# A change to a kernel

A Trainium2 kernel in raw Bass. Each change is traced through the code before it is run; then its result is given, and at the end why.

## The inputs

From the reference program:

~~~python
D_MODEL = 1024
BATCH = 1
SEQ = 256
DEPTH = 2
GRID_W = 64
CTX_LEN = 256
N_MIXERS = 3
MIX_CONV = 0
MIX_ATTN = 1
MIX_MLSTM = 2
NORM_EPS = 1e-6
FFN_HIDDEN = 2816
CONV_WIDTH = 3
ATTN_HEAD_DIM = 128
ATTN_Q_HEADS = D_MODEL // ATTN_HEAD_DIM
ATTN_KV_HEADS = 2
ATTN_GROUP = ATTN_Q_HEADS // ATTN_KV_HEADS
ATTN_Q_DIM = ATTN_Q_HEADS * ATTN_HEAD_DIM
ATTN_KV_DIM = ATTN_KV_HEADS * ATTN_HEAD_DIM
ATTN_QKV_DIM = ATTN_Q_DIM + 2 * ATTN_KV_DIM
Q_BLOCK = 128
ROPE_THETA = 10000.0
MLSTM_HEADS = 4
MLSTM_DV = D_MODEL // MLSTM_HEADS
MLSTM_DK = MLSTM_DV // 2
MLSTM_CHUNK = 64
MLSTM_KD = MLSTM_HEADS * MLSTM_DK
MLSTM_N_GATES = 4 * MLSTM_HEADS
MLSTM_KVG_DIM = MLSTM_KD + D_MODEL + MLSTM_N_GATES
MLSTM_IN_DIM = MLSTM_KVG_DIM + MLSTM_KD + D_MODEL
N_MEM = 256
D_MIX = D_MODEL
SB_HEADS = 8
SB_HEAD_DIM = (D_MIX // 2) // SB_HEADS
SB_WIDTH = SB_HEADS * SB_HEAD_DIM
SB_BLOCK = 128
RET_HEADS = 4
RET_HEAD_DIM = (D_MIX // 2) // RET_HEADS
RET_WIDTH = RET_HEADS * RET_HEAD_DIM
def setup_inputs(seed=0):
    out = dict(first_inputs(seed))
    for name, value in second_inputs(seed + 1).items():
        if name != "x":
            out[name + "_2"] = value
    return out
def setup_inputs(seed=0):
    import zlib
    import numpy as np
    out = dict(_drawn_inputs(seed))
    spreads = {}
    factors = {'attn_q_g': 6.551,
     'attn_k_g': 6.704,
     'mix_norm_2': 3.548,
     'sb_norm_2': 4.801,
     'ret_norm_2': 5.603,
     'xa_norm_2': 8.0,
     'mem_norm_2': 7.642,
     'peer_norm_2': 8.139,
     'final_norm_2': 32.161}
    for name, (base, spread) in spreads.items():
        noise = np.random.default_rng([zlib.crc32(name.encode()), seed]).standard_normal(out[name].shape)
        drawn = base * np.exp(spread * noise) if base else spread * noise
        out[name] = jnp.asarray(drawn.astype(out[name].dtype))
    for name, factor in factors.items():
        out[name] = (out[name] * factor).astype(out[name].dtype)
    return out
~~~

## The kernel

This version passes the check below. Parts that the changes do not touch are left out, as marked.

~~~python
from contextlib import ExitStack, contextmanager
import numpy as np
P = 128
D = 1024
KD = D // P
TOK = 256
F = 2816
KF = F // P
SLOTS = 4
MOD_UNITS = 144
MOD_TILE = [3, 0, 4, 5, 1, 6, 2, 7]
MOD_BY_PE, MOD_BY_DVE = (1, 4, 6), (0, 2, 3, 5, 7)
# ... lines 13 to 15 left out
UNIT = 1024
UNITS_1 = 4 * (2 * KF + 2 * KD * 2) + 24 + 8 + 12 + 8
UNITS_ROUTED = 28 + 8 + 8 + 16 + 8 + 16 + 4
UNITS_2 = UNITS_ROUTED + 2 * 128
# ... lines 20 to 24 left out
SBH, SBD = 8, 64
RH = 4
XH = 4
PH, PK, NK = 8, 16, 128
SPAN = 384
CTX, LAT = slice(0, TOK), slice(TOK, 2 * TOK)
ROUTING, SPREAD, TRIP = NK // 4, 4, 12
GROUPS = TOK // SPREAD
TRIPS, TRIP_GROUPS = (NK - ROUTING) // TRIP, TRIP * 2 // 3
# ... lines 34 to 40 stand in the diff
UNITS_H = 28
CONSTS = ["ident", "ones", "iota", "zeros"]
CONST_COLS = P * len(CONSTS) + 1
MIX_CONSTS = ["ones64", "tri", "causal", "turn_ret"]
MIX_COLS = P * len(MIX_CONSTS) + 2 * TOK + RH * SPAN
# ... lines 46 to 69 stand in the diff
def tile_out(c):
    return c + 1 + 2 * sum(c >= tiles.stop for tiles in QUERY_TILES)
def scores_out(u, s):
    return query_tiles(u).stop + 2 * u + s + 1
# ... lines 74 to 81 left out
    def next(self, k=1):
        self.n += k
        return self.at(self.n)
# ... lines 85 to 87 left out
def repeat(eng, trips, tallies, per):
    start = {t.name: t.n for t in tallies}
    with eng.Fori(0, trips) as i:
        for t in tallies:
            if per.get(t.name):
                t.loops.append((i, per[t.name]))
        yield i
        went = {t.name: t.n - start[t.name] for t in tallies if t.n != start[t.name]}
        wanted = {name: per.get(name) for name in went}
        assert went == wanted, (went, wanted)
    for t in tallies:
        if per.get(t.name):
            t.loops.pop()
            t.n = start[t.name] + trips * per[t.name]
def two_blocks(nc, io):
# ... lines 103 to 107 left out
    with ctx:
        def sb(name, cols, dt=f32):
# ... lines 110 to 121 left out
        vecs2 = sb("vecs2", VEC2_COLS)
        layer_vecs = sb("layer_vecs", LAYER_VECS)
        stats = sb("stats", 64)
# ... lines 125 to 127 left out
        roots_of, inverse_of, query_scale, key_scale, row_scale = rms[:, 0:4], rms[:, 4:8], rms[:, 8:10], rms[:, 10:12], rms[:, 12:14]
# ... lines 129 to 136 left out
            def take(self, name, cols, dt=f32, **dims):
                start, self.at = self.at, self.at + cols
                assert self.at <= self.end, (name, self.at - self.end)
                tile = nc.alloc_sbuf_tensor_at(name, [P, cols], dt, offset=region + 4 * start)[:, :]
                if dims:
                    (k, n), = dims.items()
                    tile = tile.rearrange(f"p ({k} t) -> p {k} t", **{k: n})
                return tile
# ... lines 145 to 151 left out
        def arena(first=0):
            return Area(arena_at + first, arena_cols - first)
# ... lines 154 to 191 left out
        x2 = area.take("x2", KD * TOK, k=KD)
        h2 = area.take("h2", KD * TOK, k=KD)
# ... lines 194 to 237 left out
        best_p = area.take("best_p", TOK, u32)
        half_u = area.take("half_u", 2 * TOK, u32, a=2)
        area.at += 2 * TOK
# ... lines 241 to 246 stand in the diff
        hot_area_rows = Area(0, HOT)
        hot_rows = hot_area_rows.take("hot_rows", 3 * SPREAD * P, f32r).rearrange("p (c q n) -> p c q n", c=3, q=SPREAD)
        hot_gated = hot_area_rows.take("hot_gated", 4 * SPREAD * P, f32r)\
# ... lines 250 to 271 left out
        after = P * len(MIX_CONSTS)
# ... lines 273 to 275 left out
        ident, ones = const("ident"), const("ones")
        ps_pairs = [ctx.enter_context(nc.psum_tensor(f"bank{n}", [P, 1024], f32)) for n in range(4)]
        ps = [ps_pairs[n // 2][:, n % 2 * 512:(n % 2 + 1) * 512] for n in range(8)]
# ... lines 279 to 291 left out
        def mod_col(layer, sub, kind, tile, stream, n=1):
# ... lines 293 to 301 left out
        raw_full = [sem(f"raw_full{s}") for s in range(SLOTS)]
        unit_used = sem("unit_used")
        for name in [
# ... lines 305 to 317 left out
            "key_scale", "tile_high", "tile_low",
# ... lines 319 to 325 left out
            "score_ready", "max_ready", "exp_ready", "prob_ready", "flipped", "flip_copied", "pv_ready", "o_copied",
            "z_ready", "z_copied", "soft_ready", "stick_in", "stick_summed", "stick_arg", "stick_exp", "broken", "broken_o",
            "ret_scored", "ret_decayed", "ret_o",
            "mixed_ready", "mean_ready", "centred",
            "best_ready", "gate_exp", "choice_ready", "choice_flipped", "picked_ready",
            "rows_ready", "hot_ready", "spread", "spread_kept", "spread_copied",
# ... lines 332 to 338 stand in the diff
        def tallies():
            return {n: Tally(n) for n in S}
        block = ctx.enter_context(nc.Block())
        @block.sync
        def _(sp):
            unit = Tally("unit_used")
            def issue(src, cols=UNIT):
                n = unit.n
                if n >= SLOTS:
                    sp.wait_ge(S["low_ready"], unit.value(1 - SLOTS))
                sp.dma_start(raw[:, n % SLOTS * UNIT:n % SLOTS * UNIT + cols], src).then_inc(raw_full[n % SLOTS], 16)
                unit.next()
            def stream(src, count, first=0):
                start = 0
                while unit.n < SLOTS and start < count:
                    issue(src[first + start])
                    start += 1
                trips = (count - start) // 8
                if trips:
                    with repeat(sp, trips, [unit], {"unit_used": 8}) as i:
                        for s in range(8):
                            issue(src[first + (i * 8 + (start + s))])
                for n in range(start + 8 * trips, count):
                    issue(src[first + n])
# ... lines 363 to 368 left out
            def mod_load(s, unit):
                sp.dma_start(mod_raw[:, s * UNIT:(s + 1) * UNIT], io["mod_w"][unit]).then_inc(mod_full[s], 16)
            sp.dma_start(vecs, io["vecs"]).then_inc(cond_loaded, 16)
            sp.dma_start(cond_row, io["cond_rows"]).then_inc(cond_loaded, 16)
            for s in range(8):
                mod_load(s, s)
            sp.dma_start(consts[:, :], io["consts"]).then_inc(x_loaded, 16)
            sp.dma_start(x1[:, :, CTX], io["ctx"]).then_inc(x_loaded, 16)
            sp.dma_start(x1[:, :, LAT], io["x"]).then_inc(x_loaded, 16)
            by_pe, by_dve = Tally("mod_used_pe"), Tally("mod_used_dve")
            by_dve.n = JUNK + len(MOD_BY_DVE)
            for s in range(8):
                if s in MOD_BY_PE:
                    sp.wait_ge(S["mod_used_pe"], by_pe.next())
                else:
                    sp.wait_ge(S["mod_used_dve"], by_dve.next())
# ... lines 385 to 387 left out
            sp.dma_start(vecs2[:, :], io["vecs2"]).then_inc(loaded, 16)
            sp.dma_start(tables_a, io["tables_a"]).then_inc(loaded, 16)
            for n in range(4):
# ... lines 391 to 393 left out
                if n == 3:
                    stream(io["qkv"], 12)
                    stream(io["attn_o"], 8)
                for half in range(2):
                    begun = SLOTS if n == half == 0 else 0
# ... lines 399 to 405 stand in the diff
                stream(io["xa_q"], 8, layer * 8)
                stream(io["xa_o"], 8, layer * 8)
                for u in range(4):
                    for c in query_tiles(u):
                        issue(io["peer_q"][layer * 16 + c])
                    issue(io["keys"][layer * 4 + u], 512)
                stream(io["experts"], NK, layer * 256)
                def acts_load(pair, slot, stored=1):
                    if stored:
                        sp.wait_ge(S[f"spilled{slot}"], spilled[slot].next(16 * stored))
                    sp.dma_start(acts_in[:, 2 * slot:2 * slot + 2, :], acts_dram[pair]).then_inc(S[f"acts_back{slot}"], 16)
# ... lines 417 to 420 left out
                sp.wait_ge(S["weighted"], weighted.next(2))
                acts_load(2, 0, 0)
                with repeat(sp, NK // 4 - 2, [unit, *spilled], {"unit_used": 4, "spilled0": 16, "spilled1": 16}) as i:
                    for n in range(4):
                        issue(io["experts"][i * 4 + (layer * 256 + (NK + 8 + n))])
                        if n % 2:
                            acts_load(i * 2 + (3 + n // 2), 1 - n // 2)
                sp.wait_ge(S["weighted"], weighted.next(NK - 6))
# ... lines 429 to 438 stand in the diff
            T = tallies()
            all_t = list(T.values())
            def low_part(slot):
                col = slice(slot * UNIT, (slot + 1) * UNIT)
                pool.wait_ge(S["high_ready"], T["high_ready"].next())
                pool.tensor_tensor(low[:, col], raw[:, col], high[:, col].bitcast(f32), ALU.subtract)\
                    .then_inc(S["low_ready"], 1)
            def low_parts(units):
                with repeat(pool, units // SLOTS, all_t, {"high_ready": SLOTS}):
                    for slot in range(SLOTS):
# ... lines 449 to 455 stand in the diff
                low_parts(UNITS_H - SLOTS)
                pool.wait_ge(S["head_ready"], T["head_ready"].next(4))
                for slot in range(SLOTS):
                    low_part(slot)
                low_parts(UNITS_POOL - UNITS_H - SLOTS)
                T["high_ready"].next(UNITS_2 - UNITS_POOL)
        @block.tensor
        def _(pe):
            T = tallies()
            all_t = list(T.values())
            unit = T["unit_used"]
            def take():
                slot = unit.n % SLOTS
                pe.wait_ge(S["low_ready"], unit.next())
                return [part[:, slot * UNIT:(slot + 1) * UNIT] for part in (high, low)]
# ... lines 471 to 500 left out
            def wait(name, k=1):
                pe.wait_ge(S[name], T[name].next(k))
            def stay_busy(n, bank):
                for _ in range(n):
                    pe.matmul(ps[bank][:, P:2 * P], ident, ones, start=True, stop=True)
            def norm_sums(sq, cols, gathered=True, alone=True):
                def add(k):
# ... lines 508 to 521 left out
            def norm_scale(cols, alone=True, late=False):
                if alone and not late:
                    stay_busy(*FILL_INVERSE)
                wait("inverted")
                for c in range((cols.stop - cols.start) // P):
                    mm = pe.matmul(ps[7][:, c * P:(c + 1) * P], inverse_of[:, c:c + 1].to_broadcast([P, P]), ident,
                                   start=True, stop=True)
                mm.then_inc(S["scale_ready"], 1)
                if alone:
                    stay_busy(*((2, 6) if late else FILL_TILE[cols.stop - cols.start]))
            def norm(sq, cols):
                norm_sums(sq, cols)
                norm_scale(cols)
# ... lines 535 to 540 left out
                    wait("normed", per_tile)
# ... lines 542 to 549 left out
                T["normed"].next(per_tile * (KD - KD // 2))
# ... lines 551 to 612 left out
                T["evacuated"].next(token_tiles)
# ... lines 614 to 731 left out
            for c in range(8):
                mm = pe.matmul(ps[4 + c // 4][:, c % 4 * P:(c % 4 + 1) * P], head_inverse[:, c:c + 1].to_broadcast([P, P]),
                               ident, start=True, stop=True)
# ... lines 735 to 741 left out
            wait("head_ready")
            turn_queries(2, 7)
            query(7)
            def last_queries():
# ... lines 746 to 748 left out
                mm.then_inc(S["head_summed"], 1)
            T["evacuated"].next(QH + KVH)
            wait("head_ready", 2)
            project_rows([ps[2 + s][:, 0:KVH * HD] for s in range(4)], pair_rows(h1_hi, h1_lo), KVH * HD, between=last_queries)
            T["evacuated"].next(4)
            wait("head_ready", 2)
# ... lines 755 to 763 left out
            whole = slice(0, TOK)
            T["squared"].next(KD)
            def layer_sums():
                wait("gathered")
                pe.wait_ge(S["squared"], T["squared"].value())
                for k in (0, KD - 1):
                    for c in range(2):
# ... lines 771 to 777 stand in the diff
                def between_first(u, first):
                    if u == 1:
                        layer_sums()
                    if u == 2:
                        norm_scale(whole, alone=False)
# ... lines 783 to 801 left out
                wait("mix_loaded", 16)
                for hd in range(SBH):
                    if hd >= 4:
                        wait("z_copied")
# ... lines 806 to 909 left out
                evacuated, split = T["evacuated"].n, T["split"].n + KD
# ... lines 911 to 913 left out
                            wait("tile_low", KD)
# ... lines 915 to 933 left out
                def hidden(e):
                    wait("gelu_done")
                    project(ps[e % 2][:, 0:TOK], h)
                def spread(g):
                    wait("hot_ready")
                    wait("spread_copied")
# ... lines 940 to 943 left out
                    mm.then_inc(S["spread"], 1)
# ... lines 945 to 947 left out
                wait("choice_ready")
                for a in (2, 0, 1):
                    for s in range(2):
                        mm = pe.transpose(ps[4 + a][:, s * P:(s + 1) * P], choice[:, a, s * P:(s + 1) * P], ident)
                    mm.then_inc(S["choice_flipped"], 1)
# ... lines 953 to 958 left out
                def output(b, first=False, last=False):
                    wait("weighted")
                    w = take()
                    for s in range(2):
                        for half in range(2):
                            mm = paired3(ps[4 + 2 * s + half][:, :],
# ... lines 965 to 973 stand in the diff
                    output(m % 2, first=(m == 0))
# ... lines 975 to 982 stand in the diff
                wait("rows_copied", 2)
                for k in range(KD):
                    flip_rows(0, k)
                wait("rows_copied")
                for k in range(KD):
                    if k == KD // 2:
                        wait("row_copied")
                    mm = flip_rows(1, k)
                    if k % 2:
# ... lines 992 to 1000 stand in the diff
            all_t = list(T.values())
            def wait(name, k=1):
                act.wait_ge(S[name], T[name].next(k))
            def refill():
# ... lines 1005 to 1010 left out
                act.activation(high[:, slot * UNIT:(slot + 1) * UNIT], raw[:, slot * UNIT:(slot + 1) * UNIT], ACT.Copy)\
                    .then_inc(S["high_ready"], 1)
            def used(k=1):
                for n in range(k):
                    wait("unit_used")
                    refill()
            T["gelu_done"].n = 2
            T["spread"].n = 2
            def square(x, sq, k, cols):
                act.activation(sq[:, k, cols], x[:, k, cols], ACT.Square).then_inc(S["squared"], 1)
# ... lines 1021 to 1036 left out
            def roots(cols):
                wait("summed")
                n = (cols.stop - cols.start) // P
                act.activation(roots_of[:, 0:n], ps[6][:, 0:n], ACT.Sqrt, bias=eps, scale=1.0 / D).then_inc(S["rooted"], 1)
            def shift(layer, sub, streams):
                wait("vectors_ready")
                for k in range(KD):
                    for cols, stream in streams:
                        wait("scaled")
                        out = h1_hi[:, k, cols] if len(streams) == 2 else h3_hi[:, k, :]
                        act.activation(out, h1[:, k, cols], ACT.Identity,
                                       bias=mod_col(layer, sub, 0, k, stream)).then_inc(S["normed"], 1)
# ... lines 1049 to 1084 left out
            def softmax_heads(items, scale, keys, out, n_out, ahead=None):
# ... lines 1086 to 1093 left out
                def exponentials(n):
                    wait("max_ready")
                    act.activation(probs[:, n % 2, 0:keys], score_bank(n)[:, 0:keys], ACT.Exp,
                                   bias=stats[:, 2 + n % 2:3 + n % 2], scale=scale(n),
                                   accum_out=stats[:, 4 + n % 2:5 + n % 2]).then_inc(S["exp_ready"], 1)
# ... lines 1099 to 1150 left out
            def heads_to_sbuf(parts, first):
                for u, (out, squared) in enumerate(parts):
# ... lines 1153 to 1155 left out
                    act.activation(by_halves(squared), bank, ACT.Square).then_inc(S["evacuated"], 1)
                    refill()
            def head_root(first, n):
                wait("head_summed")
                act.activation(head_roots[:, first:first + n], ps[6][:, first:first + n], ACT.Sqrt, bias=eps, scale=1.0 / HD)\
                    .then_inc(S["head_rooted"], 1)
# ... lines 1162 to 1169 left out
            for s in range(4):
                act.activation(av[:, s, :], ps[2 + s][:, 0:KVH * HD], ACT.Copy).then_inc(S["evacuated"], 1)
            T["evacuated"].next(14)
            softmax_heads([(h, qt) for h in range(QH) for qt in range(2)], lambda n: head_inverse[:, 8 + n:9 + n], 512,
                          lambda h, qt: ao_hi[:, h:h + 1, qt * P:(qt + 1) * P], 1)
            residual_squares(x1, squares1, LAT, 1)
# ... lines 1176 to 1182 stand in the diff
                act.dma_start(tables_m, io["tables_m"]).then_inc(S["mix_loaded"], 16)
                used(6)
                wait("mem_loaded", 16)
                squares(mem_raw, mem_squares, whole)
                used(4)
# ... lines 1188 to 1192 left out
                for c in range(4):
                    used(1)
                    wait("evacuated")
                    act.activation(r_g[:, c, :], r_g[:, c, :], ACT.Silu).then_inc(S["gate_ready"], 1)
                act.preload_act_table_set("natural_log_exp_and_others")
                for hd in range(SBH):
                    wait("z_ready")
                    act.activation(z[:, hd * SPAN:(hd + 1) * SPAN], ps[hd % 4][:, 0:SPAN], ACT.Copy, scale=SBD ** -0.5)\
                        .then_inc(S["z_copied"], 1)
                for half in range(2):
                    wait("z_copied", 4)
                    part = slice(half * 4 * SPAN, (half + 1) * 4 * SPAN)
                    act.activation(soft[:, part], z[:, part], ACT.Abs).then_inc(S["act_step"], 1)
                    wait("act_step")
                    act.activation(soft[:, part], soft[:, part], ACT.Exp, scale=-1.0).then_inc(S["act_step"], 1)
                    wait("act_step")
                    act.activation(soft[:, part], soft[:, part], ACT.Ln, bias=1.0).then_inc(S["soft_ready"], 1)
                def memory_keys(c, bank):
                    wait("unit_used")
                    act.activation(by_halves(x_k[:, c, :]), unpaired(ps[bank][:, 0:TOK]), ACT.Copy).then_inc(S["evacuated"], 1)
# ... lines 1213 to 1270 left out
                def tile_high(k):
                    wait("scaled")
                    act.activation(h2_hi[:, k, :], h2[:, k, :], ACT.Copy).then_inc(S["tile_high"], 1)
                for u in range(4):
# ... lines 1275 to 1286 left out
                    for s in range(2):
                        act.activation(scores[:, s, 4 * u:4 * u + 4, :],
                                       ps[key_bank(u) + s][:, :].rearrange("p (c k) -> p c k", c=4), ACT.Copy,
                                       scale=key_scale[:, s:s + 1])\
# ... lines 1291 to 1316 left out
                wait("best_ready")
                act.activation(choice[:, 2, :], choice[:, 2, :], ACT.Exp).then_inc(S["gate_exp"], 1)
# ... lines 1319 to 1322 left out
                for a, out in ((2, gates_of), (0, picked[:, 1, :]), (1, picked[:, 0, :])):
                    wait("choice_flipped")
                    act.activation(out, ps[4 + a][:, 0:TOK], ACT.Copy).then_inc(S["picked_ready"], 1)
                def keep_spread(g, first):
                    wait("spread")
                    sums = ps_pairs[1 + g % 2][:, :].rearrange("p (q n a) -> p a n q", q=SPREAD, a=2)
                    act.activation(weight_of[:, :, bass.ds(first, SPREAD)], sums[:, 0], ACT.Copy).then_inc(S["spread_kept"], 1)
# ... lines 1330 to 1339 left out
                with repeat(act, TRIPS - 1, all_t, {"unit_used": TRIP, "gelu_done": TRIP, "spread": TRIP_GROUPS,
                                                    "spilled0": 4 * TRIP, "spilled1": 4 * TRIP}) as i:
                    trip(i)
                trip(TRIPS - 1, last=True)
                for n in range(2):
                    T[f"spilled{n}"].next(16)
# ... lines 1346 to 1352 stand in the diff
                    act.activation(y_rows[:, 0, half * 512:(half + 1) * 512], ps[4 + half][:, :], ACT.Copy)\
                        .then_inc(S["rows_copied"], 1)
                wait("unit_used")
                act.activation(y_rows[:, 1, 0:512], ps[6][:, :], ACT.Copy).then_inc(S["rows_copied"], 1)
                refill()
                for b in range(4):
                    T["residual_added"].next()
# ... lines 1360 to 1370 stand in the diff
            all_t = list(T.values())
            def wait(name, k=1):
                dve.wait_ge(S[name], T[name].next(k))
            def mark(ins):
                ins.then_inc(S["dve_step"], 1)
                T["dve_step"].next()
            def settle():
                dve.wait_ge(S["dve_step"], T["dve_step"].value())
            def hold():
                dve.memset(idle[:, 13:14], 0.0)
            def invert(n):
                wait("rooted")
                dve.reciprocal(inverse_of[:, 0:n], roots_of[:, 0:n]).then_inc(S["inverted"], 1)
            def norm(x, h, cols, gains, done, split=None, inverted=False, last_low=False, kept_low=False):
                if not inverted:
                    invert((cols.stop - cols.start) // P)
                if kept_low:
                    low_parts(1)
                wait("scale_ready")
                for k in range(KD):
                    if last_low and k == 1:
                        low_parts(1)
                    for c, g in gains(k):
                        dve.scalar_tensor_tensor(out=h[:, k, c], in0=x[:, k, c], scalar=g,
                                                 in1=ps[7][:, c.start - cols.start:c.stop - cols.start],
                                                 op0=ALU.mult, op1=ALU.mult).then_inc(S[done], 1)
                    if split and k >= 1:
                        split(k - 1)
                if split:
                    split(KD - 1)
# ... lines 1401 to 1410 left out
            def low_parts(units):
                for _ in range(units):
                    slot = T["high_ready"].n % SLOTS
                    col = slice(slot * UNIT, (slot + 1) * UNIT)
                    wait("high_ready")
                    lower(low[:, col], raw[:, col], high[:, col]).then_inc(S["low_ready"], 1)
# ... lines 1417 to 1489 left out
            def late_sum(slot, u, stream):
                dve.wait_ge(S["late_used"], T["late_used"].next())
                dve.tensor_tensor_reduce(out=late_junk,
                                         in0=late_raw[:, (2 * slot + u) * UNIT:(2 * slot + u + 1) * UNIT], in1=cond_rows[:, stream, :],
                                         scale=1.0, scalar=0.0, op0=ALU.mult, op1=ALU.add,
                                         accum_out=mod_sums[:, 0, 2 * u + stream:2 * u + stream + 1])\
# ... lines 1496 to 1513 left out
                    dve.tensor_copy(by_halves(x2[:, o, :]), total).then_inc(S["residual_added"], 1)
# ... lines 1515 to 1554 left out
            for half in range(2):
                c = 16 * half
                units = list(enumerate(MOD_BY_DVE))
                for turn in ([[(u, s, stream) for u, s in units] for stream in range(2)] if half == 0 else
# ... lines 1559 to 1561 left out
                    for u, s, stream in turn:
# ... lines 1563 to 1565 left out
                        dve.tensor_tensor_reduce(out=mod_junk[:, n * UNIT:(n + 1) * UNIT],
                                                 in0=mod_raw[:, s * UNIT:(s + 1) * UNIT], in1=cond_rows[:, stream, :],
                                                 scale=1.0, scalar=0.0, op0=ALU.mult, op1=ALU.add,
                                                 accum_out=mod_sums[:, half, 2 * u + stream:2 * u + stream + 1])\
# ... lines 1570 to 1596 left out
            def modulated(layer, sub, cols, streams, **first):
                def split(k):
# ... lines 1599 to 1673 left out
                dve.tensor_tensor(part, part, tmp, ALU.add).then_inc(S["head_ready"], 1)
# ... lines 1675 to 1680 left out
                dve.tensor_tensor(part, part, tmp, ALU.add).then_inc(S["head_ready"], 1)
# ... lines 1682 to 1699 left out
            wait("head_rooted")
# ... lines 1701 to 1713 left out
            assert T["high_ready"].n == UNITS_1 + SLOTS
            whole = slice(0, TOK)
            def plain(x, parts, first, h=h2):
                def split(k):
                    wait("normed")
# ... lines 1719 to 1726 stand in the diff
                mark(dve.reciprocal(row_scale, roots_of[:, 0:2]))
                wait("scale_ready")
                mark(dve.tensor_copy(inverse_tile, ps[7][:, 0:TOK]))
# ... lines 1730 to 1748 left out
                wait("rooted")
                dve.reciprocal(inverse_of[:, 0:2], roots_of[:, 0:2]).then_inc(S["inverted"], 1)
                for c in range(4):
                    scaled_tile(r_qk[:, 4 + c, :], c)
                wait("scale_ready")
# ... lines 1754 to 1788 left out
                        dve.tensor_tensor(diag(soft, hd), diag(soft, hd), mask, ALU.mult).then_inc(S["stick_in"], 1)
# ... lines 1790 to 1796 left out
                    dve.tensor_tensor(stick[:, col], ps[hd % 4][:, 0:SPAN], z[:, col], ALU.add).then_inc(S["stick_arg"], 1)
# ... lines 1798 to 1862 left out
                    dve.wait_ge(S["evacuated"], T["evacuated"].at(evacuated + tile_out(c)))
                    lower(by_halves(p_q_lo[:, c, :]), unpaired(ps[c % 4][:, 0:TOK]), by_halves(p_q_hi[:, c, :]))\
                        .then_inc(S["split"], 1)
                def tile_low(k):
                    wait("tile_high")
                    lower(h2_lo[:, k, :], h2[:, k, :], h2_hi[:, k, :]).then_inc(S["tile_low"], 1)
                def best_16(values, src, where, groups, between=None):
                    step = iter(range(5))
                    def end():
# ... lines 1872 to 1982 left out
                    dve.tensor_tensor(out, sums[:, 1], out, ALU.add).then_inc(S["spread_copied"], 1)
                    T["spread_copied"].next()
                hold()
                with repeat(dve, TRIPS, all_t, {"spread": TRIP_GROUPS, "hot_ready": TRIP_GROUPS, "rows_ready": TRIP_GROUPS,
                                                "spread_kept": TRIP_GROUPS, "spread_copied": TRIP_GROUPS}) as i:
                    for e in range(TRIP):
# ... lines 1989 to 1994 left out
                        if e % 3 < 2:
                            wait("hot_ready")
                def weigh(m, j):
                    if m % 2 == 0:
                        wait(f"acts_back{m // 2 % 2}", 16)
                    b = m % 2
                    for out in (weighed_hi[:, b, :], weighed[:, b, :]):
                        mark(dve.tensor_tensor(out, acts_in[:, m % 4, :], weight_of[:, j, :], ALU.mult))
                    settle()
                    lower(weighed_lo[:, b, :], weighed[:, b, :], weighed_hi[:, b, :]).then_inc(S["weighted"], 1)
                dve.wait_ge(S["spread_copied"], T["spread_copied"].value(2))
# ... lines 2006 to 2008 left out
                dve.wait_ge(S["low_ready"], T["high_ready"].value())
                hold()
                with repeat(dve, NK // 4 - 1, all_t, {"unit_used": 4, "dve_step": 8, "high_ready": 4,
                                                      "acts_back0": 16, "acts_back1": 16}) as i:
                    for m in range(4):
# ... lines 2014 to 2031 stand in the diff
                                      x2[:, 2 * b:2 * b + 2, :], ALU.add).then_inc(S["residual_added"], 1)
                    own_residual(1)
                    if b:
                        next_tiles(b - 1)
                next_tiles(3)
                wait("squared", 3)
# ... lines 2038 to 2041 left out
                mark(dve.tensor_tensor(squares0[:, 0, :], squares0[:, 0, :], squares0[:, 1, :], ALU.add))
                wait("squared")
                settle()
                mark(dve.tensor_tensor(squares0[:, 0, :], squares0[:, 0, :], squares0[:, 6, :], ALU.add))
# ... lines 2046 to 2052 stand in the diff
        "ident": np.eye(P),
        "ones": np.ones((P, P)),
        "ones64": (i[:, None] // SBD == i[None, :] // SBD),
        "tri": i[:, None] >= i[None, :],
# ... lines 2057 to 2060 left out
    for name, half in (("turn_axial", 32), ("turn_ret", 64)):
# ... lines 2062 to 2100 left out
def columns(v):
    return v.reshape(-1, P).T
def features(x):
    return np.ascontiguousarray(x.T.reshape(KD, P, -1).transpose(1, 0, 2))
def kernel(**inputs):
# ... lines 2106 to 2114 left out
    experts = np.empty((2, NK, 2, P, UNIT), np.float32)
# ... lines 2116 to 2121 left out
    per_layer = [columns(np.concatenate([a[n][l] for n in
                 ("mix_norm_2", "sb_norm_2", "ret_norm_2", "xa_norm_2", "mem_norm_2", "peer_norm_2")])) for l in range(2)]
    vecs = np.concatenate([
        twice(columns(a["mod_b"])), twice(columns(a["norm_g"])), columns(a["conv_k"]), columns(a["attn_q_g"]),
        columns(a["attn_k_g"]),
        np.stack([columns(a["c"]), columns(a["c_ctx"])], axis=2).reshape(P, 16)], axis=1)
    consts, tables_a, tables_m = constant_columns()
    early, late = mod_units(a["mod_w"])
    arrays = {
# ... lines 2131 to 2137 stand in the diff
        "mem": features(a["mem_2"][0]),
        "cond_rows": np.concatenate([a["c"].reshape(1, D), a["c_ctx"].reshape(1, D)], axis=1),
        "mod_w": early,
# ... lines 2141 to 2159 left out
        "experts": ordered.reshape(512, P, UNIT),
    }
    nc = bacc.Bacc("TRN2", target_bir_lowering=False, num_devices=1, dynamic_dma_scratch_size=1024)
    feeds, io = {}, {}
    for name, array in arrays.items():
# ... lines 2165 to 2171 stand in the diff
~~~

## The check

Each version is built for the chip and then run in the instruction-level simulator with its race detector on. The run must end, and the outputs must be finite and agree with the reference within bounds. A version can fail by a data race, a semaphore race, a deadlock, NaN or inf, wrong values, a read of memory that it has not written, or a refusal by the build. The simulator fills memory that was never written with NaN and refuses most reads of bytes that still belong to an earlier tile. The race detector takes semaphore waits and drains, with what follows from them, as order. Queue order serves between TensorE's matmuls and transposes, except in the row-tile case below; on another engine it does not order a compute instruction's write after an earlier compute instruction's read, whatever the distance. It also counts as data races, when nothing orders them, two engines on one PSUM bank and 32-partition quadrant, reads included; two matmuls from different row tiles of one tiling mode into one bank and quadrant; and two Pool instructions in which different Q7 cores both read or both write the same 16 partitions, the cores being counted from each operand's start partition. A wait on an engine's compute instruction covers its earlier compute instructions. Most reads of SBUF or PSUM bytes last written under another tensor's name are refused, padding included.

## Change 1, to the kernel above

~~~diff
--- before.py
+++ after.py
@@ -34,7 +34,6 @@
 PAIRS = NK // 2
 UNITS_POOL = UNITS_ROUTED + NK
 FILL_SQUARES, FILL_INVERSE = {512: (5, 7), 256: (2, 7)}, (3, 7)
-FILL_END = 32
 FILL_TILE = {512: (8, 6), 256: (4, 6)}
 FILL_WEIGHED = 11
 FILL_FIRST = 5
@@ -46,24 +45,8 @@
 V_MODB, V_NORMG, V_CONVK, V_QG, V_KG, V_C = 0, 288, 384, 408, 409, 410
 VEC_COLS = 426
 LAYER_VECS = 40
-V_FINAL = 2 * LAYER_VECS
-VEC2_COLS = V_FINAL + 8
-PER_LAYER = {
-    "unit_used": UNITS_2, "mem_loaded": 16, "mix_loaded": 16, "x2_stored": 16, "x2_back": 16, "residual_added": 2 * KD + 4, "evacuated": 68,
-    "squared": 3 * KD + 2 + 4, "gathered": 4, "summed": 4, "rooted": 4, "inverted": 3, "scale_ready": 3, "normed": 4 * KD,
-    "z_ready": SBH, "z_copied": SBH, "soft_ready": 2, "stick_in": SBH, "stick_summed": SBH, "stick_arg": SBH,
-    "stick_exp": SBH, "broken": 1, "broken_o": 1,
-    "head_turned": 4, "head_ready": 4, "ret_scored": RH, "ret_decayed": RH, "ret_o": 1,
-    "head_summed": 3, "head_rooted": 2, "head_inverted": 2, "head_scaled": 2, "mean_ready": 1, "centred": 1, "mixed_ready": 1,
-    "score_ready": 2 * XH, "max_ready": 2 * XH, "exp_ready": 2 * XH, "prob_ready": 2 * XH, "flipped": 2 * XH,
-    "flip_copied": 2 * XH, "pv_ready": 2 * XH, "o_copied": 2 * XH,
-    "best_ready": 1, "gate_exp": 1, "choice_ready": 1, "choice_flipped": 3, "picked_ready": 3,
-    "rows_ready": GROUPS, "hot_ready": GROUPS, "spread": GROUPS, "spread_kept": GROUPS, "spread_copied": GROUPS,
-    "spilled0": 8 * PAIRS, "spilled1": 8 * PAIRS, "acts_back0": 8 * PAIRS, "acts_back1": 8 * PAIRS,
-    "gelu_done": NK, "weighted": NK,
-    "rows_done": 1, "rows_copied": 3, "row_copied": 1, "rows_flipped": 4, "act_step": 4 + SBH, "dve_step": 607, "high_ready": UNITS_2, "low_ready": UNITS_2,
-    "key_scale": 1, "tile_high": KD, "tile_low": KD, "split": 4 * KD + 2 * XH + 16, "gate_ready": 4, "scaled": 2 * KD,
-}
+LAYERS = 2
+VEC2_COLS = LAYERS * LAYER_VECS
 QUERY_TILES = (range(0, 5), range(5, 9), range(9, 16), range(16, 16))
 def query_tiles(u):
     return QUERY_TILES[u]
@@ -241,6 +224,10 @@
         choice = area.take("choice", 3 * TOK, a=3)
         weight_of = arena().take("weight_of", NK * TOK, j=NK)
         y_rows = arena(4096).take("y_rows", 2 * D, s=2)
+        rows_out = arena(2048).take("rows_out", 2 * D, s=2)
+        gain_rows = arena(6144).take("gain_rows", D)
+        square_rows = arena(7168).take("square_rows", 4 * 512, n=4)
+        row_parts, row_bias, row_roots, row_inverse = [stats[:, 52 + c:52 + c + n] for c, n in ((0, 4), (4, 2), (6, 2), (8, 2))]
         h2_hi = h2_area.take("h2_hi", KD * TOK, f32r, k=KD)
         h2_lo = h2_area.take("h2_lo", KD * TOK, f32r, k=KD)
         hot = Area(0, HOT).take("hot", HOT)
@@ -332,7 +319,7 @@
             "spilled0", "spilled1", "acts_back0", "acts_back1",
             "gelu_done", "weighted", "rows_done", "rows_copied", "row_copied", "rows_flipped",
             "act_step", "dve_step",
-            "out_ready", "out_stored",
+            "gain_loaded", "row_squared", "row_biased", "row_rooted", "row_inverted", "row_gained", "left_ready", "right_ready", "out_stored",
         ]:
             sem(name)
         S = sems
@@ -399,7 +386,7 @@
                     stream(io["w13"], 2 * HALF - begun, n * 2 * KF + half * 2 * HALF + begun)
                     stream_down(io["w2"][n], half)
             spilled, weighted = [Tally("spilled0"), Tally("spilled1")], Tally("weighted")
-            with repeat(sp, 2, [unit, *spilled, weighted], PER_LAYER) as layer:
+            for layer in range(LAYERS):
                 stream(io["w_in"], 28, layer * 28)
                 stream(io["xa_kv"], 16, layer * 16)
                 stream(io["w_out"], 8, layer * 8)
@@ -429,10 +416,13 @@
                 weighted.next(4)
                 acts_load(PAIRS - 1, 1, 0)
             assert unit.n == UNITS
-            stream(io["experts"], SLOTS)
-            for first, end in ((0, 4), (4, 7), (7, KD)):
-                sp.wait_ge(S["out_ready"], end)
-                sp.dma_start(io["out"][:, first:end, :], h2[:, first:end, :]).then_inc(S["out_stored"], 16)
+            sp.wait_ge(S["left_ready"], 1)
+            sp.wait_ge(S["right_ready"], 1)
+            sp.dma_start(io["out"][0], rows_out[:, 0, :]).then_inc(S["out_stored"], 16)
+            for half, ready in enumerate(("left_ready", "right_ready")):
+                sp.wait_ge(S[ready], 2)
+                sp.dma_start(io["out"][1][:, half * 512:(half + 1) * 512], rows_out[:, 1, half * 512:(half + 1) * 512])\
+                    .then_inc(S["out_stored"], 16)
             sp.wait_ge(S["out_stored"], 48)
         @block.gpsimd
         def _(pool):
@@ -449,7 +439,7 @@
                         low_part(slot)
             T["high_ready"].n = UNITS_1 + SLOTS
             T["head_ready"].n = 5
-            with repeat(pool, 2, all_t, PER_LAYER):
+            for layer in range(LAYERS):
                 pool.wait_ge(S["low_ready"], T["high_ready"].value())
                 for slot in range(SLOTS):
                     low_part(slot)
@@ -771,7 +761,7 @@
                         mm = pe.matmul(ps[6][:, c:c + 1], squares0[:, k, c * P:(c + 1) * P], ones[:, 0:1],
                                        start=(k == c == 0), stop=(k == KD - 1), skip_group_check=True)
                 mm.then_inc(S["summed"], 1)
-            with repeat(pe, 2, all_t, PER_LAYER):
+            for layer in range(LAYERS):
                 def tile_scaled(k):
                     wait("normed")
                     wait("split")
@@ -965,9 +955,10 @@
                                          [part[:, b, s * P:(s + 1) * P] for part in (weighed_hi, weighed_lo)],
                                          [part[:, half * 512:(half + 1) * 512] for part in w], first, last,
                                          skip_group_check=True)
-                        if last and s == 0:
-                            mm.then_inc(S["rows_done"], 1)
-                    mm.then_inc(unit_used, 1)
+                            if last and (layer == LAYERS - 1 or (s, half) == (0, 1)):
+                                mm.then_inc(S["rows_done"], 1)
+                    if not (last and layer == LAYERS - 1):
+                        mm.then_inc(unit_used, 1)
                 pe.wait_ge(S["gelu_done"], T["gelu_done"].value(1))
                 stay_busy(FILL_WEIGHED, 0)
                 for m in range(4):
@@ -975,8 +966,16 @@
                 with repeat(pe, NK // 4 - 2, all_t, {"unit_used": 4, "weighted": 4}):
                     for m in range(4):
                         output(m % 2)
+                wait("x2_back", 16)
+                if layer == LAYERS - 1:
+                    for s in range(2):
+                        for k in range(KD):
+                            pe.matmul(ps[4 + 2 * s + k // 4][:, k % 4 * P:(k % 4 + 1) * P], x2[:, k, s * P:(s + 1) * P], ident,
+                                      start=False, stop=False, skip_group_check=True)
                 for m in range(4):
                     output(m % 2, last=(m == 3))
+                if layer == LAYERS - 1:
+                    break
                 def flip_rows(s, k):
                     return pe.transpose(ps[k // 2][:, k % 2 * TOK + s * P:k % 2 * TOK + (s + 1) * P],
                                         y_rows[:, s, k * P:(k + 1) * P], ident)
@@ -992,9 +991,6 @@
                         mm.then_inc(S["rows_flipped"], 1)
                 T["residual_added"].next(KD // 2)
                 T["squared"].next(4)
-            stay_busy(FILL_END, 6)
-            layer_sums()
-            norm_scale(whole, alone=False)
         @block.scalar
         def _(act):
             T = tallies()
@@ -1176,7 +1172,7 @@
             act.wait_ge(loaded, 32)
             ffn(1, 2, LAT, one, (None, None), x2, squares0, (h2_hi, lambda k: vecs2[:, k:k + 1]))
             whole = slice(0, TOK)
-            with repeat(act, 2, all_t, PER_LAYER) as layer:
+            for layer in range(LAYERS):
                 used(2)
                 roots(whole)
                 act.dma_start(mem_raw, io["mem"]).then_inc(S["mem_loaded"], 16)
@@ -1346,7 +1342,12 @@
                 with repeat(act, NK // 4 - 4, all_t, {"unit_used": 4}):
                     used(4)
                 act.dma_start(x2, x2_dram).then_inc(S["x2_back"], 16)
+                if layer == LAYERS - 1:
+                    act.dma_start(gain_rows, io["final_rows"]).then_inc(S["gain_loaded"], 16)
                 act.preload_act_table_set("sqrt_and_others")
+                if layer == LAYERS - 1:
+                    used(12)
+                    break
                 used(15)
                 wait("rows_done")
                 for half in range(2):
@@ -1360,11 +1361,27 @@
                     act.wait_ge(S["residual_added"], T["residual_added"].value(2))
                     for k in (2 * b, 2 * b + 1):
                         act.activation(h2_hi[:, k, :], x2[:, k, :], ACT.Copy,
-                                       scale=vecs2[:, bass.ds(layer * LAYER_VECS + (LAYER_VECS + k), 1)])\
+                                       scale=vecs2[:, LAYER_VECS + k:LAYER_VECS + k + 1])\
                             .then_inc(S["normed"], 1)
                     act.activation(squares0[:, 2 * b:2 * b + 2, :], x2[:, 2 * b:2 * b + 2, :], ACT.Square)\
                         .then_inc(S["squared"], 1)
-            roots(whole)
+            def row_root(s):
+                wait("row_biased")
+                act.wait_ge(S["row_squared"], 2 * s + 2)
+                act.activation(row_roots[:, s:s + 1], row_parts[:, 2 * s + 1:2 * s + 2], ACT.Sqrt, bias=row_bias[:, s:s + 1],
+                               scale=1.0 / D).then_inc(S["row_rooted"], 1)
+            for s in range(2):
+                for half in range(2):
+                    wait("rows_done")
+                    n = 2 * s + half
+                    act.activation(square_rows[:, n, :], ps[4 + n][:, :], ACT.Square, accum_out=row_parts[:, n:n + 1])\
+                        .then_inc(S["row_squared"], 1)
+                row_root(s)
+            for s in range(2):
+                act.wait_ge(S["row_gained"], 2 * s + 1)
+                wait("row_inverted")
+                act.activation(rows_out[:, s, 0:512], y_rows[:, s, 0:512], ACT.Copy, scale=row_inverse[:, s:s + 1])\
+                    .then_inc(S["left_ready"], 1)
         @block.vector
         def _(dve):
             T = tallies()
@@ -1719,8 +1736,8 @@
                     lower(parts[1][:, k, :], h[:, k, :], parts[0][:, k, :]).then_inc(S["split"], 1)
                 T["scaled"].next(KD)
                 norm(x, h, whole, lambda k: [(whole, layer_vecs[:, first + k:first + k + 1])], "scaled", split)
-            with repeat(dve, 2, all_t, PER_LAYER) as layer:
-                mark(dve.tensor_copy(layer_vecs[:, :], vecs2[:, bass.ds(layer * LAYER_VECS, LAYER_VECS)]))
+            for layer in range(LAYERS):
+                mark(dve.tensor_copy(layer_vecs[:, :], vecs2[:, layer * LAYER_VECS:(layer + 1) * LAYER_VECS]))
                 settle()
                 wait("rooted")
                 dve.reciprocal(inverse_of[:, 0:2], roots_of[:, 0:2]).then_inc(S["inverted"], 1)
@@ -2014,18 +2031,22 @@
                         wait("unit_used")
                         weigh(m + 2, i * 4 + (m + 2))
                         low_parts(1)
-                for m in range(3):
+                for m in range(2):
                     wait("unit_used")
-                    if m < 2:
-                        weigh(m + 2, NK - 2 + m)
-                    low_parts(1)
+                    weigh(m + 2, NK - 2 + m)
+                    if layer < LAYERS - 1:
+                        low_parts(1)
+                if layer == LAYERS - 1:
+                    break
+                wait("unit_used")
+                low_parts(1)
                 wait("unit_used")
                 dve.tensor_copy(y_rows[:, 1, 512:D], ps[7][:, :]).then_inc(S["row_copied"], 1)
                 wait("x2_back", 16)
                 def next_tiles(b):
                     for k in (2 * b, 2 * b + 1):
                         lower_gained(k, x2[:, k, :], (h2_hi, h2_lo),
-                                     vecs2[:, bass.ds(layer * LAYER_VECS + (LAYER_VECS + k), 1)])
+                                     vecs2[:, LAYER_VECS + k:LAYER_VECS + k + 1])
                 for b in range(4):
                     wait("rows_flipped")
                     dve.tensor_tensor(x2[:, 2 * b:2 * b + 2, :], ps[b][:, :].rearrange("p (k t) -> p k t", k=2),
@@ -2046,7 +2067,31 @@
                 settle()
                 dve.memset(idle[:, 11:12], 0.0).then_inc(S["gathered"], 1)
                 low_parts(1)
-            norm(x2, h2, whole, lambda k: [(whole, vecs2[:, V_FINAL + k:V_FINAL + k + 1])], "out_ready")
+            def gained_rows(s, half):
+                n, cols = 2 * s + half, slice(half * 512, (half + 1) * 512)
+                wait("rows_done")
+                dve.tensor_tensor(y_rows[:, s, cols], ps[4 + n][:, :], gain_rows[:, cols], ALU.mult).then_inc(S["row_gained"], 1)
+            def row_bias_of(s):
+                dve.wait_ge(S["row_squared"], 2 * s + 1)
+                dve.tensor_scalar(row_bias[:, s:s + 1], row_parts[:, 2 * s:2 * s + 1], 1.0 / D, 1e-6, ALU.mult, ALU.add)\
+                    .then_inc(S["row_biased"], 1)
+            def scaled_rows_out(s):
+                wait("row_rooted")
+                dve.reciprocal(row_inverse[:, s:s + 1], row_roots[:, s:s + 1]).then_inc(S["row_inverted"], 1)
+                dve.wait_ge(S["row_gained"], 2 * s + 2)
+                dve.wait_ge(S["row_inverted"], s + 1)
+                dve.tensor_scalar(rows_out[:, s, 512:D], y_rows[:, s, 512:D], row_inverse[:, s:s + 1], None, ALU.mult)\
+                    .then_inc(S["right_ready"], 1)
+            T["rows_done"].next(LAYERS - 1)
+            dve.wait_ge(S["gain_loaded"], 16)
+            gained_rows(0, 0)
+            row_bias_of(0)
+            gained_rows(0, 1)
+            gained_rows(1, 0)
+            row_bias_of(1)
+            gained_rows(1, 1)
+            scaled_rows_out(0)
+            scaled_rows_out(1)
 def constant_columns():
     i = np.arange(P)
     one = {
@@ -2131,7 +2176,8 @@
         "consts": consts,
         "tables_a": tables_a,
         "tables_m": tables_m,
-        "vecs2": np.concatenate(per_layer + [columns(a["final_norm_2"])], axis=1),
+        "vecs2": np.concatenate(per_layer, axis=1),
+        "final_rows": np.broadcast_to(a["final_norm_2"].reshape(1, D), (P, D)),
         "vecs": vecs,
         "x": features(a["x"][0]),
         "ctx": features(a["ctx"][0]),
@@ -2165,7 +2211,7 @@
         array = np.ascontiguousarray(array)
         feeds[f"in_{name}"] = array
         io[name] = nc.dram_tensor(f"in_{name}", array.shape, mybir.dt.from_np(array.dtype), kind="ExternalInput").ap()
-    io["out"] = nc.dram_tensor("out", (P, KD, TOK), mybir.dt.float32, kind="ExternalOutput").ap()
+    io["out"] = nc.dram_tensor("out", (2, P, D), mybir.dt.float32, kind="ExternalOutput").ap()
     two_blocks(nc, io)
     got = run_bass_kernel_spmd(nc, [feeds], core_ids=[0]).results[0]["out"]
-    return np.ascontiguousarray(np.asarray(got).transpose(2, 1, 0).reshape(1, TOK, D))
+    return np.ascontiguousarray(np.asarray(got).reshape(1, TOK, D))
~~~

### Trace

1. Hunks in order.
 - `FILL_END`, `V_FINAL` and `PER_LAYER` go; `LAYERS = 2` and `VEC2_COLS` = 80 arrive.
 - New tiles are `rows_out` (arena 2048..4095), `gain_rows` (6144..7167), `square_rows` (7168..9215) and four views of `stats` columns 52..61.
 - Semaphore `out_ready` goes; `gain_loaded`, the `row_*` names, `left_ready` and `right_ready` come.
 - The layer loops on SP, Pool, PE, Act and DVE become Python loops.
 - SP loses the 4 dummy units and stores rows from `rows_out`.
 - PE waits on `x2_back`, adds x2 transposed into banks 4 to 7 in the last layer, and marks `rows_done` per bank there.
 - Act loads `gain_rows`, stops after `used(12)`, then squares and scales rows.
 - DVE stops early in the last layer, then multiplies by the gains and scales.
 - The host gains `final_rows`, and `out` becomes (2, P, D).

2. Does unrolling change any tally? `repeat` asserted `went == wanted` for each moved tally, so one iteration already advanced each by its per-layer amount. Two Python passes give the same sums. PE's new `wait("x2_back", 16)` asks for 16 in layer 0 and 32 in layer 1, and Act's DMA adds 16 each layer. The printed `.value()` reads in the layer body are of tallies that the same engine moves. The body of `Tally.at` is left out; nothing printed contradicts this.

3. Do the stream counts still close without the 4 dummy units? In the output phase Act has consumed 112 of 128 outputs when it issues `act.dma_start(x2, x2_dram)`, since layer 0 has 15 + 1 left after it. Refills run 4 ahead, so at that point units up to 116 have their high part. `used(12)` brings this to 128 exactly. Pool's `UNITS_POOL` units include the first 4 output units. DVE's 31 trips of 4 bring the low parts to 128, and the last layer then skips the 4 low parts meant for a following layer. SP's streams end at `UNITS`. All agree.

4. Can the new PE wait deadlock? PE has finished 4 + 30·4 = 124 outputs when it reaches `wait("x2_back", 16)`. Act needs 112 of them before issuing the DMA, so the wait is satisfiable. DVE weighs 2 + 124 + 2 = 128 times and needs 126 `unit_used` marks in the phase. Act needs 124. PE gives 127, omitting only the last. No wait is left short.

5. Is the x2 addition right? The stationary operand is `x2[:, k, s*P:(s+1)*P]`, [features, tokens], and the moving operand is `ident`, so the product is [tokens, features]. It goes to bank 4 + 2s + k//4, columns (k%4)·128, which matches the halves that `output` writes. `start=False` adds where the bits are set. The first output, with `first=True`, wrote all 512 columns, so the bits are set. The Trainium skill's PSUM page gives that accumulate rule. Values hold.

6. Do the new tiles overwrite live bytes? They lie inside `weight_of`, 256 columns per j: `rows_out` is j 8..15, `y_rows` 16..23, `gain_rows` 24..27, `square_rows` 28..35. The `gain_rows` DMA follows Act's 112th `unit_used` of the phase. That follows PE's wait on `weighted` and hence DVE's reads of those j. The other three are written after `rows_done`. `x2`'s offset is set by lines left out; layer 0 already holds it beside `y_rows`. `h2` is taken right after x2 and is free at the end, but whether `rows_out` lies on it cannot be shown.

7. `rows_done` numbers: layer 0 gives 1, through `(s, half) == (0, 1)`. The last layer gives 2, 3, 4, 5 for banks 4, 5, 6, 7. Act waited for 1 in layer 0, then waits for 2, 3, 4, 5. DVE sets its tally by `T["rows_done"].next(LAYERS - 1)` to 1 and then also waits for 2, 3, 4, 5. Both engines are therefore released on the same bank by the same value.

8. What orders Act and DVE on bank 4? Act runs `wait("rows_done")` (2), then `act.activation(square_rows[:, n, :], ps[4 + n][:, :], ACT.Square, ...)` with n = 0. DVE runs `dve.wait_ge(S["gain_loaded"], 16)`, `wait("rows_done")` (2), then `dve.tensor_tensor(y_rows[:, s, cols], ps[4 + n][:, :], gain_rows[:, cols], ALU.mult)` with n = 0. The `gain_loaded` DMA was issued before Act's `used(12)`, so its arrival says nothing about the square. DVE's first wait on `row_squared` is in `row_bias_of(0)`, after this multiply. Act waits on `row_biased` only in `row_root(0)`, after both squares of s = 0. Neither read follows the other. Both cover all 128 partitions of bank 4. The Trainium skill's PSUM page says that a ScalarE read and a VectorE read of one bank and quadrant collide, and the check counts reads.

9. Do the other banks repeat it? For bank 5, Act's square gives `row_squared` 2, while DVE has only seen 1 before `gained_rows(0, 1)`. Unordered again. For bank 6, DVE has still seen only 1, and Act's third square follows `row_biased` 1, not `gained_rows(1, 0)`. Bank 7: DVE has seen 3, and the square there is the fourth. All four banks lack an order.

10. The remaining tail: `row_root` waits for both partial sums and the bias, each reciprocal follows `row_rooted`, and each half of `rows_out` is written before its store's wait (`left_ready`, `right_ready`). `out_stored` reaches 3·16 = 48. The root uses sum0/D + 1e-6 + sum1/D, which is the RMS formula. Operands are fp32 with one PSUM input per DVE instruction, which is legal. Nothing here fails earlier.

11. Weighing: counts, values and storage hold as far as printed. The fault met first is step 8: Act's Square and DVE's multiply read PSUM bank 4 with no wait between them, then banks 5 to 7 likewise. The missing order is there on every schedule. The forecast is a data race reported as a PSUM bank conflict in the final row norm.

Verdict before the run: it fails with a data race (chance of passing: 4 in 100).

### Result

The version failed with a data race.

~~~text
PsumBankConflict: PSUM bank conflict (core 0): Activation READ(bank2) and the earlier DVE READ(bank2) both use PSUM bank 4, partitions 0-31, and nothing orders them: the earlier instruction is DVE instruction #4394 and engine Activation is only synchronized with DVE instructions through #4393.
Prior Instruction I-28172 : DVE TensorTensor wait:S[rows_done]>=2 out=[dt.float32@y_rows_115_set:[[2048, 128], [1, 512]]] in=[dt.float32@bank2_set:[[1024, 128], [1, 512]], dt.float32@gain_rows_117_set:[[1024, 128], [1, 512]]] op=AluOpType.mult  update:S[row_gained]++1
Current Instruction I-21743 : ACT Activation wait:S[rows_done]>=2 out=[dt.float32@square_rows_118_set:[[2048, 128], [1, 512]], dt.float32@stats_set+52:[[64, 128], [1, 1]]] in=[dt.float32@bank2_set:[[1024, 128], [1, 512]], 0, 1, 0] func=ActivationFunctionType.Square  update:S[row_squared]++1
~~~

## Trying a fix

Step 8 found it: I-28172, DVE #4394, multiplies bank 4 and I-21743 squares it, both on `rows_done` 2; Activation knows DVE only through #4393. Step 9 covers banks 5 to 7. A wait on `row_squared` n + 1 inside `gained_rows` orders all four pairs.

~~~diff
--- before.py
+++ after.py
@@ -2071,4 +2071,5 @@
                 n, cols = 2 * s + half, slice(half * 512, (half + 1) * 512)
                 wait("rows_done")
+                dve.wait_ge(S["row_squared"], n + 1)
                 dve.tensor_tensor(y_rows[:, s, cols], ps[4 + n][:, :], gain_rows[:, cols], ALU.mult).then_inc(S["row_gained"], 1)
             def row_bias_of(s):
~~~

Each multiply of bank 4 + n now follows the square that brings `row_squared` to n + 1. No cycle forms: squares 1 and 2 need no DVE result of this tail, and square 3 needs only `row_biased` 1, which follows `row_squared` 1 and 2 at most. `row_gained` is awaited only after all squares. The remaining risk is a second fault in left-out storage, such as columns 52 to 61 of `stats`; a pass is likely. Chance of passing: 85 in 100.

The patched version passed the check.

The run confirms the added `dve.wait_ge(S["row_squared"], n + 1)` on all four banks; nothing was run on a chip. The patch cures the fault. It gives up overlap of square and multiply on one bank, and the bank 6 multiply now also stands behind `row_root(0)`. No other printed place needs mending.

## Why change 1 failed

The deciding rule, in the message and the Trainium skill's PSUM page, is that two engines may not use one bank and quadrant unordered, reads included. Before the change each bank had one reader here: Activation copied banks 4, 5 and 6 to `y_rows` and DVE bank 7, and the final norm gave bank 6 to `roots` and bank 7 to DVE.

A chip would be harmed if the reads overlap, which is likely since one increment releases both: the page reports `PSUM_COLLISION`, status 1004, and mostly wrong data for colliding reads, ScalarE with VectorE included. Not run on a chip.

The trace in hindsight. Step 8 decided it, and it holds.

Step 9's extension to banks 5, 6 and 7 agrees with the code, but the failing run stopped at bank 4 and names no other pair. The patch orders all four at once, so no run tested the others alone.

Step 4's 128 weighings include two that stand in left-out lines. Step 6 left open where `x2` lies and whether `rows_out` lies on `h2`, and step 2 left the body of `Tally.at` unseen. The patched version keeps these allocations, the unrolled loops and the x2 addition into PSUM, so the check accepts them; a simulator pass settles nothing about a chip.

To carry over. When a change makes two engines use one PSUM bank and quadrant, reads included, check that waits order one access after the other; a shared wait on the matmul's semaphore orders neither reader against the other, and a ScalarE read and a VectorE read of one bank and quadrant that overlap in time still collide.
